# A change to a kernel

A Trainium2 kernel in raw Bass. Each change is traced through the code before it is run; then its result is given, and at the end why.

## The inputs

From the reference program:

~~~python
D_MODEL = 1024
BATCH = 1
SEQ = 256
DEPTH = 1
MLA_HEADS = 8
MLA_NOPE = 64
MLA_ROPE = 32
MLA_QK = MLA_NOPE + MLA_ROPE
MLA_V = 64
MLA_W = MLA_HEADS * MLA_V
MLA_Q_RANK = 256
MLA_KV_RANK = 128
ROPE_THETA = 10000.0
Q_BLOCK = 128
RWKV_HEADS = 8
RWKV_N = 64
RWKV_W = RWKV_HEADS * RWKV_N
DECAY_LORA = 64
AAA_LORA = 64
GATE_LORA = 128
MIX_W = MLA_W + RWKV_W
MLA_IN = MLA_Q_RANK + MLA_KV_RANK + MLA_ROPE
RWKV_IN = 3 * RWKV_W + DECAY_LORA + AAA_LORA + GATE_LORA
IN_W = MLA_IN + RWKV_IN
N_GROUPS = 4
EXPERTS_PER_GROUP = 8
N_EXPERTS = N_GROUPS * EXPERTS_PER_GROUP
TOP_K = 2
D_EXPERT = 256
NORM_EPS = 1e-6
LNX_EPS = 64e-5
DEPTH_2 = 2
A_HEADS = 8
A_NOPE = 64
A_ROPE = 32
A_KV_RANK = 128
A_V_DIM = 64
A_SCALE = (A_NOPE + A_ROPE) ** -0.5
IDX_HEADS = 8
IDX_DIM = 64
TOPK_MAX = 256
B_HEADS = 4
B_QK_DIM = 64
B_V_DIM = 2 * B_QK_DIM
C_HEADS = 16
C_GROUPS = 4
C_HPG = C_HEADS // C_GROUPS
C_DIM = 64
CMP_LEN = 32
CMP_STRIDE = 16
CMP_HIDDEN = 128
SEL_BLOCK = 64
SEL_TOPN = 16
def setup_inputs(seed=0):
    out = dict(first_inputs(seed))
    for name, value in second_inputs(seed + 1).items():
        if name != "x":
            out[name + "_2"] = value
    return out
def setup_inputs(seed=0):
    import zlib
    import numpy as np
    out = dict(_drawn_inputs(seed))
    spreads = {}
    factors = {'g_cq': 3.49,
     'rw_w2': 3.15,
     'rw_k_k': 4.184,
     'rw_k_a': 4.534,
     'rw_lnx_g': 2.893,
     'rw_lnx_b': 3.533,
     'b_group': 5.366,
     'b_expert': 4.38,
     'norm_mix_2': 5.955,
     'norm_ffn_2': 6.47,
     'norm_final_2': 8.102,
     'ev_kv_gain_2': 8.0,
     'ev_lambda_2': 7.837,
     'ev_subln_2': 8.0,
     'od_cmp_pe_2': 15.657}
    for name, (base, spread) in spreads.items():
        noise = np.random.default_rng([zlib.crc32(name.encode()), seed]).standard_normal(out[name].shape)
        drawn = base * np.exp(spread * noise) if base else spread * noise
        out[name] = __import__('jax').numpy.asarray(drawn.astype(out[name].dtype))
    for name, factor in factors.items():
        out[name] = (out[name] * factor).astype(out[name].dtype)
    return out
~~~

## The kernel

This version passes the check below. Parts that the changes do not touch are left out, as marked.

~~~python
from contextlib import ExitStack, nullcontext
import numpy as np
import concourse.bass as bass
from concourse import mybir
ALU = mybir.AluOpType
ACT = mybir.ActivationFunctionType
AX_X = mybir.AxisListType.X
F32 = mybir.dt.float32
BF16 = mybir.dt.bfloat16
F16 = mybir.dt.float16
I32 = mybir.dt.int32
P = 128
SEQ = 256
TT = SEQ // P
# ... lines 15 to 24 left out
MLA_H, MLA_NOPE, MLA_ROPE, MLA_V = 8, 64, 32, 64
MLA_QK = MLA_NOPE + MLA_ROPE
Q_RANK, KV_RANK = 256, 128
MLA_IN = Q_RANK + KV_RANK + MLA_ROPE
RW_H, RW_N = 8, 64
RW_W = RW_H * RW_N
RW_IN = 3 * RW_W + 64 + 64 + 128
IN_W = MLA_IN + RW_IN
N_GROUPS, PER_GROUP = 4, 8
N_EXPERTS = N_GROUPS * PER_GROUP
D_EXPERT = 256
CAP = 32
GROUP = P // CAP
# ... lines 38 to 45 stand in the diff
ODD_SPLITS = [1024] + [256] * 6 + [48]
ODD_IN = sum(ODD_SPLITS)
C_H, C_G, C_DIM = 16, 4, 64
CMP_LEN, CMP_STRIDE = 32, 16
N_CMP = SEQ // CMP_STRIDE - 1
# ... lines 51 to 54 left out
def shape_constants():
# ... lines 56 to 67 left out
    c["pair_rows"] = (t[:, None] // CMP_KEYS == np.arange(P // CMP_KEYS)[None, :]).astype(np.float32)
    half = P // 2
    i, j = t[:, None], t[None, :]
    upto = (i <= j).astype(np.float32) - (i < half)
    before = (i < j).astype(np.float32) - (i < half)
# ... lines 73 to 85 stand in the diff
        inv = (np.float32(10000.0) ** (-np.arange(0, d, 2, dtype=np.float32) / np.float32(d))).astype(np.float32)
        ang = (np.arange(SEQ, dtype=np.float32)[:, None] * inv[None]).astype(np.float32)
        cs = np.concatenate([np.cos(ang.astype(np.float64)), np.sin(ang.astype(np.float64))], axis=1)
        c[f"rope{d}"] = cs.reshape(TT, P, d).transpose(1, 0, 2).reshape(P, TT * d).astype(np.float32)
    c["rank8"] = np.tile(np.arange(8, 0, -1, dtype=np.float32)[None], (P, 1)).astype(np.float32)
# ... lines 91 to 103 left out
class Stage:
    def __init__(self, nc, name, names):
        self.nc, self.name, self.names = nc, name, names
    def __enter__(self):
        self.sems = [self.nc.alloc_semaphore(f"{self.name}_{n}") for n in self.names]
# ... lines 109 to 117 left out
def first_tiles(wt, w, tile, rows="(p c) n -> p c n"):
    wv = w.rearrange(rows, p=P)
    return [(wt[:, s, :, 0:tile], wv[:, :, s * tile:(s + 1) * tile]) for s in range(2)]
def project(nc, name, con, src, width, gain, jobs, normed=True, keep_T=None, split=False, prefetch=(), arrived=None,
# ... lines 122 to 124 left out
    with ExitStack() as ctx:
        sb = lambda n, s, d=F32: ctx.enter_context(nc.sbuf_tensor(f"{name}_{n}", s, d))
# ... lines 127 to 145 left out
        with Stage(nc, name, ["gain_in", "w0_in", "w1_in", "squares", "recips", "rstd", "normed", "turned",
                              "evac_a", "evac_v", "product", "out_a", "out_v", "vlink", "hi_ready",
                              "lo_ready", "prefetched"]) as sems:
            (gain_in, w0_in, w1_in, squares, recips, rstd, normed_ready, turned, evac_a, evac_v,
             product, out_a, out_v, vlink, hi_ready, lo_ready, prefetched) = sems
# ... lines 151 to 327 left out
        sb = lambda n, s, d=F32: ctx.enter_context(nc.sbuf_tensor(f"{name}_{n}", s, d))
        self.nc, self.con, self.src, self.gain, self.w, self.tiles, self.y = nc, con, src, gain, w, tiles, y
# ... lines 330 to 381 left out
        link = Link(dve, self.norm_link)
# ... lines 383 to 424 left out
        at, n = self.tiles[k]
# ... lines 426 to 437 left out
        sb = lambda n, s, d=F32: ctx.enter_context(nc.sbuf_tensor(f"{name}_{n}", s, d))
# ... lines 439 to 441 left out
        S = sb("S", [P, G, ncol])
# ... lines 443 to 571 left out
def swiglu(nc, name, con, hT, n_blocks, w_gate, w_up, w_down, combine, x, weights, arrived, flag=None,
           start=()):
# ... lines 574 to 577 left out
        sb = lambda n, s, d=F32: ctx.enter_context(nc.sbuf_tensor(f"{name}_{n}", s, d))
# ... lines 579 to 750 left out
    turn, at = divmod(n, 3 * GROUP)
    kind, i = divmod(at, GROUP)
    width = D if kind == 2 else D_EXPERT
    into = ring[:, n % RING, :].rearrange("p (c n) -> p c n", n=width)
# ... lines 755 to 759 left out
        sb = lambda n, s: ctx.enter_context(nc.sbuf_tensor("few_" + n, s, F32))
# ... lines 761 to 935 left out
def rope(link, eng, x, cs, tmp):
    p, tt, heads, d = x.shape
    half = d // 2
# ... lines 939 to 950 left out
def mla_prepare(nc, con, feat, qk, k_nope, positions, g_qn, g_kn):
    name = "mla"
    with ExitStack() as ctx:
        sb = lambda n, s, d=F32: ctx.enter_context(nc.sbuf_tensor(f"{name}_{n}", s, d))
# ... lines 955 to 965 left out
        rows = [qk[:, n].rearrange("p t h d -> p (t h) d") for n in range(2)]
        half = [slice(n * TT * MLA_H, (n + 1) * TT * MLA_H) for n in range(2)]
        with Stage(nc, name, ["gains_in", "k_filled", "angles", "sines", "squares", "recips", "rstd", "vlink"]) as sems:
            gains_in, k_filled, angles, sines, squares, recips, rstd, vlink = sems
            with nc.Block(no_gpsimd_drain=True) as block:
# ... lines 971 to 977 left out
                def _(pool):
                    for t in range(TT):
                        part = feat[:, t, Q_RANK + KV_RANK:MLA_IN].unsqueeze(1).broadcast_to([P, MLA_H, MLA_ROPE])
                        nc.gpsimd.tensor_copy(qk[:, 1, t, :, MLA_NOPE:MLA_QK], part).then_inc(k_filled, 1)
# ... lines 982 to 984 left out
                def _(act):
                    nc.scalar.activation(square[:, half[0], :], rows[0], ACT.Square).then_inc(squares, 1)
                    act.wait_ge(k_filled, 2 * TT)
                    nc.scalar.activation(square[:, half[1], :], rows[1], ACT.Square).then_inc(squares, 1)
# ... lines 989 to 994 left out
                def _(dve):
# ... lines 996 to 1003 left out
                    def normalise(n):
                        dve.wait_ge(rstd, n + 1)
                        shape = list(rows[n].shape)
# ... lines 1007 to 1017 left out
                    part = 2 * np.pi
# ... lines 1019 to 1037 left out
        sb = lambda n, s, d=F32: ctx.enter_context(nc.sbuf_tensor(f"{name}_{n}", s, d))
# ... lines 1039 to 1067 left out
    sb = lambda n, s: stack.enter_context(nc.sbuf_tensor(f"rw_{n}", s, F32))
    return sb("prev", [P, TT, RW_IN]), sb("mu", [P, RW_IN]), sb("lora", [P, 2, RW_W]), sb("row", [P, 7, RW_W])
def rwkv_loads(tiles, w):
    prev, mu, lora, row = tiles
# ... lines 1072 to 1075 left out
    return first, vectors
SHIFT = 112
def shifted_rows(tiles, feat):
    prev = tiles[0]
    return [(prev[1:SHIFT + 1, :, :], feat[0:SHIFT, :, :]), (prev[SHIFT + 1:P, :, :], feat[SHIFT:P - 1, :, :]),
# ... lines 1081 to 1090 stand in the diff
    W0, A0, K_K, K_A, R_K, LNX_G, LNX_B = range(7)
    KKT, RT, BBT, KT = range(4)
    prev, mu, lora, row = tiles
    with ExitStack() as ctx:
# ... lines 1095 to 1108 stand in the diff
        bonus = sb("bonus", [P, TT, RW_H])
        carry = sb("carry", [P, HP])
        loraT = sb("loraT", [P, TT, 2, P])
        early = sb("early", [P, 1])
# ... lines 1113 to 1128 stand in the diff
        G_BANK, Z_DECAY, Z_RATE, ENDS = (5, 6), (1, 2), (3, 4), 7
        TURN_BANKS = (0, 5, 6, 7)
# ... lines 1131 to 1160 stand in the diff
                    def turn(t):
                        pe.wait_ge(fed, t + 1)
                        for m in range(HP):
                            for q, x in enumerate((kkd, rd, bd, kd)):
                                ins = T.transpose(pB[:, TURN_BANKS[m], q * P:(q + 1) * P], x[:, t, m * P:(m + 1) * P],
# ... lines 1166 to 1245 stand in the diff
                        for m in range(HP):
                            ins = T.matmul(pB[:, bank, m * P:(m + 1) * P], turned4[:, HP + m, which * P:(which + 1) * P], Z[:, m, :],
                                           start=False, stop=True, skip_group_check=True)
                        return ins
                    def apply_u(t):
                        for h in range(RW_H):
                            ins = T.matmul(pB[:, U_BANK, hs(h)], XT[:, t * RW_H + h, :], rhs[:, t, hs(h)], start=True, stop=True)
# ... lines 1253 to 1259 stand in the diff
                    ones = con["counting"][0:1, P:2 * P]
                    for t in range(TT):
                        for which, banks in ((W0, Z_DECAY), (A0, Z_RATE)):
                            T.matmul(pB[:, banks[t], :], ones, row[0:1, which, :], start=True, stop=False, skip_group_check=True)
                    pe.wait_ge(squashed, 2)
# ... lines 1265 to 1278 left out
                    for t in range(TT):
                        pe.wait_ge(sig_ready, t + 1)
                        T.matmul(pB[:, Z_DECAY[t], :], con["decay_sums"][:, 0:P], sig[:, t, :], start=True, stop=True)\
                            .then_inc(sums, 1)
                    for t in range(TT):
                        pe.wait_ge(a_ready, t + 1)
                        T.matmul(pB[:, Z_RATE[t], :], con["decay_sums"][:, P:2 * P], sig[:, t, :], start=True, stop=True)\
                            .then_inc(sums, 1)
# ... lines 1287 to 1290 left out
                    ins.then_inc(ends, 1)
                    pe.wait_ge(g_out, TT)
                    pe.wait_ge(carried, 1)
                    turn(0)
                    pe.wait_ge(out_a, HP)
                    diagonal_blocks(0)
                    turn(1)
# ... lines 1298 to 1328 stand in the diff
                        ms = slice(m * P, (m + 1) * P)
                        ins = T.matmul(pB[:, S_BANK, ms], bd[:, 0, ms], U[:, 0, ms], start=False, stop=True, skip_group_check=True)
                    ins.then_inc(z_done, 1)
                    read_u(0)
                    pe.wait_ge(z_ready, 1)
                    from_state(R_BANK[1], KKT).then_inc(r_done, 1)
# ... lines 1335 to 1341 stand in the diff
                @block.scalar
                def _(act):
                    copy = lambda o, i, scale=1.0: nc.scalar.activation(o, i, ACT.Copy, scale=scale)
                    act.wait_ge(mixed, 1)
                    nc.scalar.activation(feat[:, :, 1536:1600], feat[:, :, 1536:1600], ACT.Tanh).then_inc(squashed, 1)
                    nc.scalar.activation(feat[:, :, 1664:RW_IN], feat[:, :, 1664:RW_IN], ACT.Sigmoid).then_inc(squashed, 1)
                    for t in range(TT):
                        act.wait_ge(lora_turned, t + 1)
                        copy(loraT[:, t, :, :], pB[:, (0, ENDS)[t], 0:2 * P].rearrange("p (a n) -> p a n", a=2)).then_inc(lora_out, 1)
# ... lines 1351 to 1355 left out
                    for t in range(TT):
                        act.wait_ge(lora_done, TT + t + 1)
                        copy(g[:, t, :], pB[:, G_BANK[t], :]).then_inc(g_out, 1)
                    act.wait_ge(norms, 1)
                    nc.scalar.activation(st[:, 2], st[:, 1], ACT.Sqrt).then_inc(roots, 1)
                    for t in range(TT):
                        act.wait_ge(sums, TT + t + 1)
                        nc.scalar.activation(decay[:, t, :], pB[:, Z_DECAY[t], :], ACT.Exp, scale=-DECAY).then_inc(exps, 1)
                        nc.scalar.activation(undo[:, t, :], pB[:, Z_DECAY[t], :], ACT.Exp, scale=DECAY).then_inc(exps, 1)
                        nc.scalar.activation(before[:, t, :], pB[:, Z_RATE[t], :], ACT.Exp, scale=-DECAY).then_inc(exps, 1)
                    act.wait_ge(ends, 1)
                    nc.scalar.activation(carry[:], pB[:, ENDS, 0:HP], ACT.Exp, scale=-DECAY).then_inc(carried, 1)
# ... lines 1368 to 1375 stand in the diff
                    small(0)
                    for m in range(1, HP, 2):
# ... lines 1378 to 1410 stand in the diff
                    act.wait_ge(r_done, 2)
                    copy(rhs[:, 1, :], pB[:, R_BANK[1], :], -1.0).then_inc(rhs_ready, 1)
                    act.wait_ge(u_done, 2)
                    copy(U[:, 1, :], pB[:, U_BANK, :]).then_inc(u_ready, 1)
# ... lines 1415 to 1418 left out
                def _(dve):
                    link = Link(dve, vlink)
                    vec = nc.vector
                    tt = lambda o, x, z, op=ALU.mult: link(vec.tensor_tensor(o, x, z, op))
                    rows = lambda n: row[:, n, :].unsqueeze(1).broadcast_to([P, TT, RW_W])
                    each = lambda x: x.unsqueeze(2).broadcast_to([P, RW_H, RW_N])
                    def mix(lo, hi, step):
                        x, p = feat[:, :, lo:hi], prev[:, :, lo:hi]
                        if step == 0:
                            tt(p, p, x, ALU.subtract)
                        elif step == 1:
# ... lines 1430 to 1457 stand in the diff
                        dve.wait_ge(y_done, t + 1)
                        link(vec.tensor_reduce(s0, heads1(pB[:, Y_BANK[t], :]), AX_X, ALU.add))
                        link(vec.tensor_scalar(s0, s0, 1.0 / RW_N, None, ALU.mult))
                        link(vec.tensor_tensor(heads1(yt), heads1(pB[:, Y_BANK[t], :]), each(s0), ALU.subtract))
# ... lines 1462 to 1464 left out
                        vec.reciprocal(s2, s1).then_inc(recips, 1)
# ... lines 1466 to 1473 left out
                    mix(3 * RW_W, RW_IN, 2).then_inc(mixed, 1)
# ... lines 1475 to 1481 left out
                    vec.reciprocal(st[:, 1], st[:, 0]).then_inc(norms, 1)
# ... lines 1483 to 1491 left out
                    for t in range(TT):
                        dve.wait_ge(exps, 3 * (t + 1))
# ... lines 1494 to 1496 left out
                        link(vec.tensor_tensor(kd[:, t], k[:, t], undo[:, t], ALU.mult))
                        dve.sem_inc(fed, 1)
                    start_small(0)
                    for m in range(0, HP, 2):
# ... lines 1501 to 1536 stand in the diff
                        ins = vec.tensor_tensor(Z[own, :, own], pB[own, S_BANK, :].rearrange("p (m c) -> p m c", m=HP)[:, :, own],
                                                carry[own, :].unsqueeze(2).broadcast_to([64, HP, 64]), ALU.mult)
                    ins.then_inc(z_ready, 1)
                    for t in range(TT):
                        finish(t)
def route(nc, con, logits, row, scratch, wT, stored, pick, selects, crowded):
    with ExitStack() as ctx:
        sb = lambda n, s, d=F32: ctx.enter_context(nc.sbuf_tensor(f"rt_{n}", s, d))
# ... lines 1545 to 1559 left out
        with Stage(nc, "rt", ["centred", "gap", "exps", "weights", "counted", "turned", "turned_out", "vlink"]) as sems:
            centred, gap, exps, weights, counted, turned, turned_out, vlink = sems
            with nc.Block(no_gpsimd_drain=True) as block:
# ... lines 1563 to 1567 left out
                def _(act):
                    act.wait_ge(centred, 1)
                    nc.scalar.activation(gexp[:], gexp[:], ACT.Exp).then_inc(exps, 1)
                    act.wait_ge(gap, 1)
                    nc.scalar.activation(top[:, E2, :], top[:, E2, :], ACT.Exp).then_inc(exps, 1)
                @block.tensor
                def _(pe):
# ... lines 1575 to 1577 left out
                    sums = [(0, [(earlier, 0)]), (1, [(every, 0), (earlier, 1)]), (2, [(every, 0), (every, 1)])]
# ... lines 1579 to 1586 left out
                    ins.then_inc(turned, 1)
                @block.vector
                def _(dve):
                    link = Link(dve, vlink)
                    tt = lambda o, x, y, op: link(nc.vector.tensor_tensor(o, x, y, op))
# ... lines 1592 to 1603 left out
                    nc.vector.tensor_tensor(gexp[:], groups, over(top[:, M, :], N_GROUPS),
                                            ALU.subtract).then_inc(centred, 1)
# ... lines 1606 to 1610 left out
                    nc.vector.tensor_tensor(top[:, E2, :], top[:, M2, :], top[:, M1, :],
                                            ALU.subtract).then_inc(gap, 1)
                    dve.wait_ge(exps, 1)
                    link(nc.vector.tensor_reduce(top[:, GSUM, :], gexp[:], AX_X, ALU.add))
                    link(nc.vector.reciprocal(top[:, GP, :], top[:, GSUM, :]))
                    dve.wait_ge(exps, 2)
# ... lines 1617 to 1649 left out
        sb = lambda n, s, d=F32: stack.enter_context(nc.sbuf_tensor("ev_" + n, s, d))
# ... lines 1651 to 1655 left out
def even_in(nc, con, x, norm, w_in, y, first, e, low, kv_gain, w_uk, w_uv, lam, subln):
    n_tiles = len(EVEN_TILES)
    with ExitStack() as ctx:
        sb = lambda n, s: ctx.enter_context(nc.sbuf_tensor("ei_" + n, s, F32))
# ... lines 1660 to 1669 left out
        part = lambda at, n, d: heads_of(y[:, :, at:at + n * d], n)
# ... lines 1671 to 1675 left out
        with Stage(nc, "in2", Projection.NAMES + side) as sems:
# ... lines 1677 to 1680 left out
            with nc.Block(no_gpsimd_drain=True) as block:
# ... lines 1682 to 1704 left out
                def _(act):
                    copy = lambda into, source, **how: nc.scalar.activation(into, source, ACT.Copy, **how)
# ... lines 1707 to 1899 left out
def even_attention(nc, con, y, e, low, outT, start):
    units = 8
    with ExitStack() as ctx:
        sb = lambda n, s, d=F32: ctx.enter_context(nc.sbuf_tensor(f"ea_{n}", s, d))
        low_max = sb("low_max", [P, 2, 2, TT])
        den = sb("den", [P, 2, 2, TT])
        part = sb("part", [P, 2, 2, TT])
# ... lines 1907 to 1909 left out
        prod, s, neg, col = sb("prod", [P, 2, 64]), sb("s", [P, 2]), sb("neg", [P, 1]), sb("col", [P, 1])
# ... lines 1911 to 1916 left out
        with Stage(nc, "ea", ["less_ready", "rooted", "spread_out", "sums", "lam_exps", "scored", "least", "exped", "weighed", "probs_turned", "probs_left",
# ... lines 1918 to 1921 left out
            with nc.Block(no_gpsimd_drain=True) as block:
# ... lines 1923 to 1927 left out
                def _(act):
                    def exps(u):
# ... lines 1930 to 2125 left out
        sb = lambda n, s: stack.enter_context(nc.sbuf_tensor("od_" + n, s, F32))
# ... lines 2127 to 2129 left out
def odd_in(nc, con, x, norm, w_in, y, first, o, pe_emb, w1, w2):
    n_tiles = len(ODD_TILES)
    n_cols = C_G * PER_G + 1
    with ExitStack() as ctx:
        sb = lambda n, s: ctx.enter_context(nc.sbuf_tensor("oi_" + n, s, F32))
# ... lines 2135 to 2141 left out
        part = lambda at: heads_of(y[:, :, at:at + C_G * C_DIM], C_G)
# ... lines 2143 to 2146 left out
        with Stage(nc, "in3", Projection.NAMES + side) as sems:
# ... lines 2148 to 2151 left out
            with nc.Block(no_gpsimd_drain=True) as block:
# ... lines 2153 to 2173 left out
                def _(act):
                    copy = lambda into, source, **how: nc.scalar.activation(into, source, ACT.Copy, **how)
# ... lines 2176 to 2317 left out
def sparse_attention(nc, con, y, o, low, outT, start):
# ... lines 2319 to 2321 left out
    with ExitStack() as ctx:
        sb = lambda n, s, d=F32: ctx.enter_context(nc.sbuf_tensor(f"nsa_{n}", s, d))
# ... lines 2324 to 2326 left out
        part = sb("part", [P, 2, 2, TT])
# ... lines 2328 to 2536 left out
BY_CHUNK = "(c p) n -> p c n"
AHEAD = {"in1": 276, "out1": 256, "in2": 248, "out2": 256, "in3": 304, "out3": 256}
def hybrid_kernel(nc, a, out):
# ... lines 2540 to 2544 left out
    with ExitStack() as ctx:
        sb = lambda n, s, d=F32: ctx.enter_context(nc.sbuf_tensor(n, s, d))
# ... lines 2547 to 2549 left out
        con = {n: t[:] for n, t in con_t.items()}
# ... lines 2551 to 2632 left out
        def out_ffn(out_name, w_out, name, layer, start=(), given_T=None):
            with ExitStack() as inner:
# ... lines 2635 to 2637 left out
                weights = tuple(inner.enter_context(nc.sbuf_tensor(f"{name}_w_{n}32", s, F32))
# ... lines 2639 to 2649 left out
            evenT = tuple(even.enter_context(nc.sbuf_tensor(f"evenT_{n}", [P, KC, SEQ], F16)) for n in ("hi", "lo"))
# ... lines 2651 to 2658 left out
            mixT = tuple(odd.enter_context(nc.sbuf_tensor(f"mixT_{n}", [P, PAIRS, SEQ], F16)) for n in ("hi", "lo"))
# ... lines 2660 to 2698 left out
~~~

## The check

Each version is built for the chip and then run in the instruction-level simulator with its race detector on. The run must end, and the outputs must be finite and agree with the reference within bounds. A version can fail by a data race, a semaphore race, a deadlock, NaN or inf, wrong values, a read of memory that it has not written, or a refusal by the build. The simulator fills memory that was never written with NaN and refuses most reads of bytes that still belong to an earlier tile.

## Change 1, to the kernel above

~~~diff
--- before.py
+++ after.py
@@ -38,8 +38,8 @@
 N_SETS = N_EXPERTS // GROUP
 RING = 14
 LNX_EPS = 64e-5
-SMALL = 32
-SMALL_LEVELS = 5
+HALF = 64
+HALF_LEVELS = 5
 EVEN_SPLITS = [512, 256, 128, 32, 512, 64, 8, 512, 512, 512]
 EVEN_IN = sum(EVEN_SPLITS)
 TOP_KEYS = 64
@@ -73,13 +73,12 @@
     c["decay_sums"] = np.concatenate([upto, before], axis=1).astype(np.float32)
     c["decay_ends"] = np.stack([(t >= half), (t < half)], axis=1).astype(np.float32)
     c["chunk_masks"] = np.concatenate([(i <= j), (i < j), (i <= j)], axis=1).astype(np.float32)
-    r, col = i % SMALL, np.arange(SMALL)[None, :]
+    r, col = i % HALF, np.arange(HALF)[None, :]
     lev = []
-    for n in range(SMALL_LEVELS):
+    for n in range(HALF_LEVELS + 1):
         b = 1 << n
         lev.append((r // (2 * b) == col // (2 * b)) & (r % (2 * b) < b) & (col % (2 * b) >= b))
-    turned = (r // 2 == col // 2) & (r % 2 == 1) & (col % 2 == 0)
-    c["small_masks"] = np.concatenate([r == col, turned] + lev, axis=1).astype(np.float32)
+    c["small_masks"] = np.concatenate([r == col] + lev, axis=1).astype(np.float32)
     inv16 = (1.0 / (np.float32(10000.0) ** (np.arange(16, dtype=np.float32) / np.float32(16)))).astype(np.float32)
     c["inv_freq"] = np.tile(inv16[None], (P, 1)).astype(np.float32)
     for d in (32, 64):
@@ -1081,10 +1080,10 @@
             (prev[0:1, 1, :], feat[P - 1:P, 0, :])]
 RW_NAMES = ["first_zero", "mixed", "v_mixed", "squashed", "lora_turned", "lora_out", "lora_done", "sig_ready", "a_ready",
             "g_out", "norms", "roots", "sums", "ends", "exps", "carried", "fed", "turned", "out_a", "out_v", "small_done",
-            "small_out", "off_ready", "xx_new", "w_done", "w_out", "xx_done", "pair_done", "at_out", "masked", "x_copied",
-            "xt_copied", "x32_a", "x32_v", "half_out", "final_x", "cleared", "r_done", "rhs_ready", "u_done", "u_ready",
+            "small_out", "off_v", "off_p", "x_new", "xt_new", "w_done", "w_out", "x_done", "pair_done", "pair_out", "masked",
+            "xt_half", "half_done", "half_out", "last_done", "final_x", "cleared", "r_done", "rhs_ready", "u_done", "u_ready",
             "z_done", "z_ready", "y_done", "recips", "y_roots", "vlink"]
-COMPACT_LEVELS = SMALL_LEVELS - 1
+V_LEVELS = 2
 def rwkv(nc, con, feat, out, tiles, constants_in, shifted):
     HT = RW_H * TT
     HP = RW_H // 2
@@ -1095,14 +1094,10 @@
         sb = lambda n, s: ctx.enter_context(nc.sbuf_tensor(f"rw_{n}", s, F32))
         sig, a, g = sb("sig", [P, TT, RW_W]), sb("a", [P, TT, RW_W]), sb("g", [P, TT, RW_W])
         kkd, rd, bd, kd = (sb(n, [P, TT, RW_W]) for n in ("kkd", "rd", "bd", "kd"))
-        work = sb("work", [P, HT * 3 * P])
+        work = sb("work", [P, HT * 4 * P])
         turned4 = sb("turned4", [P, TT * HP, 4 * P])
-        AT = sb("AT", [P, HT, P])
         XT = sb("XT", [P, HT, P])
-        Xh = sb("Xh", [P, HT, 64])
-        XX = sb("XX", [P, TT, 2, RW_H, SMALL])
-        Ws = sb("Ws", [P, TT, RW_H, SMALL])
-        ATs = sb("ATs", [P, TT, RW_H, SMALL])
+        X64, XT64, A64, Ws = (sb(n, [P, TT, RW_H, HALF]) for n in ("X64", "XT64", "A64", "Ws"))
         Z = sb("Z", [P, HP, P])
         st = sb("st", [P, 3, TT, RW_H])
         lnx = sb("lnx", [P, 4, TT, RW_H])
@@ -1113,16 +1108,15 @@
         pB = ctx.enter_context(nc.psum_tensor("rw_pB", [P, 8, 512], F32))
         wide = lambda n: work[:, n * TT * RW_W:(n + 1) * TT * RW_W].rearrange("p (t n) -> p t n", t=TT)
         decay, undo, before, tmp = (wide(n) for n in range(4))
-        EBF = work[:].rearrange("p (n c) -> p n c", n=HT)
-        off = [a[:].rearrange("p t n -> p (t n)"), rd[:].rearrange("p t n -> p (t n)")]
-        off = [x.rearrange("p (k h c) -> p k h c", k=COMPACT_LEVELS, h=RW_H) for x in off]
-        W64 = mu[:, 0:TT * RW_W].rearrange("p (t h c) -> p t h c", t=TT, h=RW_H)
+        AEBF = work[:].rearrange("p (n c) -> p n c", n=HT)
+        off = [x[:].rearrange("p k (h c) -> p k h c", h=RW_H) for x in (a, rd)]
         rhs, U, sq = sig, lora, kkd
         added, y = prev[:, :, 0:RW_W], prev[:, :, RW_W:2 * RW_W]
         rk = y
         r, k, v = (feat[:, :, n * RW_W:(n + 1) * RW_W] for n in range(3))
-        tri = con["small_masks"].rearrange("p (n c) -> p n c", c=SMALL)
-        quad = lambda i: slice(SMALL * i, SMALL * (i + 1))
+        tri = con["small_masks"].rearrange("p (n c) -> p n c", c=HALF)
+        level_mask = lambda n: tri[:, 2 + n:3 + n].broadcast_to([P, RW_H, HALF])
+        half = lambda i: slice(HALF * i, HALF * (i + 1))
         heads = lambda x: x.rearrange("p t (h d) -> p t h d", h=RW_H)
         heads1 = lambda x: x.rearrange("p (h d) -> p h d", h=RW_H)
         hs = lambda h: slice(h * RW_N, (h + 1) * RW_N)
@@ -1131,30 +1125,36 @@
         SMALL_BANKS = ((1, 3), (2, 4))
         W_BANK, X_BANK, PAIR_BANKS = (5, 7), (6, 0), ((1, 2), (3, 4))
         R_BANK, Y_BANK, S_BANK, U_BANK = (1, 2), (3, 4), 5, 7
-        bank_heads = lambda b, lo=0: pB[:, b, lo:lo + RW_H * SMALL].rearrange("p (h c) -> p h c", h=RW_H)
-        bank_both = lambda b: pB[:, b, :].rearrange("p (a h c) -> p a h c", a=2, h=RW_H)
         bank_64 = lambda b: pB[:, b, :].rearrange("p (h c) -> p h c", h=RW_H)
-        small_of = lambda t, e: pB[:, SMALL_BANKS[t][e], 0:2 * HP * SMALL].rearrange("p (a m c) -> p a m c", a=2, m=HP)
-        paired = lambda x: x.rearrange("p a (m e) c -> p a m e c", e=2)
+        small_of = lambda t, e: pB[:, SMALL_BANKS[t][e], 0:HP * HALF].rearrange("p (m c) -> p m c", m=HP)
         with Stage(nc, "rw", RW_NAMES) as sems:
             (first_zero, mixed, v_mixed, squashed, lora_turned, lora_out, lora_done, sig_ready, a_ready, g_out, norms, roots,
-             sums, ends, exps, carried, fed, turned, out_a, out_v, small_done, small_out, off_ready, xx_new, w_done, w_out,
-             xx_done, pair_done, at_out, masked, x_copied, xt_copied, x32_a, x32_v, half_out, final_x, cleared, r_done,
+             sums, ends, exps, carried, fed, turned, out_a, out_v, small_done, small_out, off_v, off_p, x_new, xt_new, w_done,
+             w_out, x_done, pair_done, pair_out, masked, xt_half, half_done, half_out, last_done, final_x, cleared, r_done,
              rhs_ready, u_done, u_ready, z_done, z_ready, y_done, recips, y_roots, vlink) = sems
             with nc.Block(no_gpsimd_drain=True) as block:
                 @block.gpsimd
                 def _(pool):
                     pool.wait_ge(*shifted)
                     nc.gpsimd.memset(prev[0:1, 0, :], 0.0).then_inc(first_zero, 1)
-                    nc.gpsimd.memset(XT[:], 0.0)
-                    nc.gpsimd.memset(Xh[:], 0.0)
+                    nc.gpsimd.memset(XT[:, :, 0:64], 0.0)
                     nc.gpsimd.memset(Z[:], 0.0).then_inc(cleared, 1)
-                    pool.wait_ge(cleared, 1)
-                    for t in range(TT):
-                        own = slice(t * RW_H, (t + 1) * RW_H)
-                        pool.wait_ge(xx_new, TT * (COMPACT_LEVELS + 1) - (TT - 1 - t))
-                        for i in (2, 3, 0, 1):
-                            nc.gpsimd.tensor_copy(XT[quad(i), own, quad(i)], XX[quad(i), t, 1, :, :]).then_inc(xt_copied, 1)
+                    def offset(t, n):
+                        pool.wait_ge(w_done, TT * (n - 2) + t + 1)
+                        nc.gpsimd.tensor_tensor(off[t][:, n % 2], A64[:, t], level_mask(n), ALU.mult).then_inc(off_p, 1)
+                    def mask(t, m):
+                        pool.wait_ge(pair_out, TT * m + t + 1)
+                        for e in range(2):
+                            own = AEBF[:, t * RW_H + 2 * m + e, P:4 * P]
+                            ins = nc.gpsimd.tensor_tensor(own, own, con["chunk_masks"], ALU.mult)
+                        ins.then_inc(masked, 1)
+                    pool.wait_ge(small_out, 2 * TT)
+                    for m in range(HP):
+                        for t in range(TT):
+                            mask(t, m)
+                        if V_LEVELS + m < HALF_LEVELS:
+                            for t in range(TT):
+                                offset(t, V_LEVELS + m)
                 @block.tensor
                 def _(pe):
                     T = nc.tensor
@@ -1166,80 +1166,65 @@
                                                   con["identity"])
                             ins.then_inc(turned, 1)
                     def part(t, h, q, lo=0, n=P):
-                        half = 64 * (h % 2)
-                        return turned4[half:half + 64, t * HP + h // 2, q * P + lo:q * P + lo + n]
+                        return turned4[half(h % 2), t * HP + h // 2, q * P + lo:q * P + lo + n]
                     def diagonal_blocks(t):
                         for m in range(HP):
-                            for which, (x, z) in enumerate(((KKT, BBT), (BBT, KKT))):
-                                for i in range(4):
-                                    for e in range(2):
-                                        ins = T.matmul(small_of(t, e)[quad(i), which, m, :], part(t, 2 * m + e, x, SMALL * i, SMALL),
-                                                       part(t, 2 * m + e, z, SMALL * i, SMALL), start=True, stop=True)
+                            for i in range(2):
+                                for e in range(2):
+                                    ins = T.matmul(small_of(t, e)[half(i), m, :], part(t, 2 * m + e, BBT, HALF * i, HALF),
+                                                   part(t, 2 * m + e, KKT, HALF * i, HALF), start=True, stop=True)
                         ins.then_inc(small_done, 1)
                     def level_w(t, n):
-                        pe.wait_ge(xx_new, TT * n + t + 1)
-                        pe.wait_ge(off_ready, 2 * t + (1 if n == 0 else 2))
+                        pe.wait_ge(x_new, TT * n + t + 1)
+                        if n < V_LEVELS:
+                            pe.wait_ge(off_v, TT * n + t + 1)
+                        else:
+                            pe.wait_ge(off_p, TT * (n - V_LEVELS) + t + 1)
                         for h in range(RW_H):
-                            for i in range(4):
-                                ins = T.matmul(bank_heads(W_BANK[t])[quad(i), h, :], off[t][quad(i), n, h, :],
-                                               XX[quad(i), t, 0, h, :], start=True, stop=True)
+                            for i in range(2):
+                                ins = T.matmul(bank_64(W_BANK[t])[half(i), h, :], off[t][half(i), n % 2, h, :], X64[half(i), t, h, :],
+                                               start=True, stop=True)
                         ins.then_inc(w_done, 1)
                     def level_x(t, n):
                         pe.wait_ge(w_out, TT * n + t + 1)
+                        pe.wait_ge(xt_new, TT * n + t + 1)
                         for h in range(RW_H):
-                            for i in range(4):
-                                T.matmul(bank_both(X_BANK[t])[quad(i), 1, h, :], Ws[quad(i), t, h, :],
-                                         XX[quad(i), t, 1, h, :], start=True, stop=True)
-                            for i in range(4):
-                                ins = T.matmul(bank_both(X_BANK[t])[quad(i), 0, h, :], XX[quad(i), t, 1, h, :],
-                                               Ws[quad(i), t, h, :], start=True, stop=True)
-                        ins.then_inc(xx_done, 1)
+                            for i in range(2):
+                                ins = T.matmul(bank_64(X_BANK[t])[half(i), h, :], XT64[half(i), t, h, :], Ws[half(i), t, h, :],
+                                               start=True, stop=True)
+                        ins.then_inc(x_done, 1)
+                    def half_xt(t):
+                        for h in range(RW_H):
+                            for i in range(2):
+                                ins = T.matmul(bank_64(W_BANK[t])[half(i), h, :], Ws[half(i), t, h, :], XT64[half(i), t, h, :],
+                                               start=True, stop=True)
+                        ins.then_inc(half_done, 1)
                     def pair(t, m):
                         if m == 0:
-                            pe.wait_ge(xx_new, TT)
                             pe.wait_ge(small_out, 2 * TT)
                         else:
-                            pe.wait_ge(masked, TT * (m - 1) + t + 1)
+                            pe.wait_ge(pair_out, TT * (m - 1) + t + 1)
                         for x, at in ((BBT, 0), (KT, 2 * P)):
                             for e in range(2):
                                 ins = T.matmul(pB[:, PAIR_BANKS[t][e], at:at + 2 * P], part(t, 2 * m + e, x),
                                                part(t, 2 * m + e, KKT, 0, 2 * P), start=True, stop=True)
                         ins.then_inc(pair_done, 1)
-                    def block32_w(t):
-                        pe.wait_ge(xx_new, TT * COMPACT_LEVELS + t + 1)
-                        pe.wait_ge(at_out, TT * HP)
+                    def last_w(t):
+                        pe.wait_ge(x_new, TT * HALF_LEVELS + t + 1)
+                        pe.wait_ge(xt_half, 2 * (t + 1))
                         for h in range(RW_H):
-                            for j in (0, 2):
-                                ins = T.matmul(bank_heads(W_BANK[t])[quad(j + 1), h, :], AT[quad(j), t * RW_H + h, quad(j + 1)],
-                                               XX[quad(j), t, 0, h, :], start=True, stop=True)
+                            ins = T.matmul(bank_64(W_BANK[t])[half(1), h, :], AEBF[half(0), t * RW_H + h, 64:P], X64[half(0), t, h, :],
+                                           start=True, stop=True)
                         ins.then_inc(w_done, 1)
-                    def block32_x(t):
-                        pe.wait_ge(w_out, TT * COMPACT_LEVELS + t + 1)
+                    def last_x(t):
+                        pe.wait_ge(half_out, t + 1)
                         for h in range(RW_H):
-                            for j in (0, 2):
-                                ins = T.matmul(bank_both(X_BANK[t])[quad(j), 1, h, :], Ws[quad(j + 1), t, h, :],
-                                               XX[quad(j + 1), t, 1, h, :], start=True, stop=True)
-                            ins = T.matmul(bank_both(X_BANK[t])[quad(1), 0, h, :], XX[quad(1), t, 1, h, :],
-                                           Ws[quad(1), t, h, :], start=True, stop=True)
-                        ins.then_inc(xx_done, 1)
-                    def block64_w(t):
-                        pe.wait_ge(x_copied, 2 * (t + 1))
-                        pe.wait_ge(x32_a, 2 * (t + 1))
-                        for h in range(RW_H):
-                            n = t * RW_H + h
-                            ins = T.matmul(bank_64(W_BANK[t])[64:P, h, :], AT[0:64, n, 64:P], Xh[0:64, n, :], start=True, stop=True)
-                        ins.then_inc(w_done, 1)
-                    def block64_x(t):
-                        pe.wait_ge(half_out, t + 1)
-                        pe.wait_ge(xt_copied, 4 * t + 2)
-                        pe.wait_ge(x32_v, t + 1)
-                        for h in range(RW_H):
-                            n = t * RW_H + h
-                            ins = T.matmul(bank_64(X_BANK[t])[0:64, h, :], W64[64:P, t, h, :], XT[64:P, n, 64:P], start=True, stop=True)
-                        ins.then_inc(xx_done, 1)
+                            ins = T.matmul(bank_64(X_BANK[t])[half(0), h, :], Ws[half(1), t, h, :], XT[half(1), t * RW_H + h, 64:P],
+                                           start=True, stop=True)
+                        ins.then_inc(last_done, 1)
                     def read_v(t, bank, which, stop):
                         for h in range(RW_H):
-                            ins = T.matmul(pB[:, bank, hs(h)], EBF[:, t * RW_H + h, which * P:(which + 1) * P], v[:, t, hs(h)],
+                            ins = T.matmul(pB[:, bank, hs(h)], AEBF[:, t * RW_H + h, which * P:(which + 1) * P], v[:, t, hs(h)],
                                            start=(h == 0), stop=stop, skip_group_check=True)
                         return ins
                     def from_state(bank, which):
@@ -1253,7 +1238,7 @@
                         ins.then_inc(u_done, 1)
                     def read_u(t):
                         for h in range(RW_H):
-                            ins = T.matmul(pB[:, Y_BANK[t], hs(h)], EBF[:, t * RW_H + h, 0:P], U[:, t, hs(h)],
+                            ins = T.matmul(pB[:, Y_BANK[t], hs(h)], AEBF[:, t * RW_H + h, P:2 * P], U[:, t, hs(h)],
                                            start=False, stop=True, skip_group_check=True)
                         ins.then_inc(y_done, 1)
                     pe.wait_ge(*constants_in)
@@ -1298,31 +1283,30 @@
                     pe.wait_ge(out_a, HP + HP // 2)
                     pe.wait_ge(out_v, HP // 2)
                     diagonal_blocks(1)
-                    for n in range(COMPACT_LEVELS):
+                    for n in range(HALF_LEVELS):
                         for t in range(TT):
                             level_w(t, n)
-                            pair(t, n)
+                            if n < HP:
+                                pair(t, n)
                         for t in range(TT):
                             level_x(t, n)
+                            if n == HALF_LEVELS - 1:
+                                half_xt(t)
+                    pe.wait_ge(v_mixed, 1)
+                    pe.wait_ge(masked, TT * HP)
+                    read_v(0, R_BANK[0], 2, True).then_inc(r_done, 1)
                     for t in range(TT):
-                        block32_w(t)
-                    pe.wait_ge(masked, TT * HP)
-                    pe.wait_ge(v_mixed, 1)
-                    read_v(0, R_BANK[0], 1, True).then_inc(r_done, 1)
+                        last_w(t)
+                    read_v(1, R_BANK[1], 2, False)
                     for t in range(TT):
-                        block32_x(t)
-                    read_v(1, R_BANK[1], 1, False)
+                        last_x(t)
                     for t in range(TT):
-                        block64_w(t)
-                        read_v(t, Y_BANK[t], 2, False)
-                    for t in range(TT):
-                        block64_x(t)
+                        read_v(t, Y_BANK[t], 3, False)
                     for m in range(HP):
                         ms = slice(m * P, (m + 1) * P)
                         T.matmul(pB[:, S_BANK, ms], kd[:, 0, ms], v[:, 0, ms], start=(m == 0), stop=False, skip_group_check=True)
                     pe.wait_ge(rhs_ready, 1)
                     pe.wait_ge(final_x, 1)
-                    pe.wait_ge(xt_copied, 4)
                     apply_u(0)
                     pe.wait_ge(u_ready, 1)
                     for m in range(HP):
@@ -1335,7 +1319,6 @@
                     from_state(Y_BANK[1], RT)
                     pe.wait_ge(rhs_ready, 2)
                     pe.wait_ge(final_x, 2)
-                    pe.wait_ge(xt_copied, 8)
                     apply_u(1)
                     pe.wait_ge(u_ready, 2)
                     read_u(1)
@@ -1368,8 +1351,7 @@
                     def small(t):
                         act.wait_ge(small_done, t + 1)
                         for e in range(2):
-                            copy(ATs[:, t].rearrange("p (m e) c -> p m e c", e=2)[:, :, e, :],
-                                 small_of(t, e)[:, 1]).then_inc(small_out, 1)
+                            copy(A64[:, t].rearrange("p (m e) c -> p m e c", e=2)[:, :, e, :], small_of(t, e)).then_inc(small_out, 1)
                     for u in range(HP):
                         act.wait_ge(turned, u + 1)
                         copy(turned4[:, u, :], pB[:, TURN_BANKS[u], :]).then_inc(out_a, 1)
@@ -1378,33 +1360,20 @@
                         act.wait_ge(turned, HP + m + 1)
                         copy(turned4[:, HP + m, :], pB[:, TURN_BANKS[m], :]).then_inc(out_a, 1)
                     small(1)
-                    for n in range(COMPACT_LEVELS):
+                    for n in range(HALF_LEVELS):
                         for t in range(TT):
                             act.wait_ge(w_done, TT * n + t + 1)
-                            copy(Ws[:, t], bank_heads(W_BANK[t])).then_inc(w_out, 1)
-                            act.wait_ge(pair_done, TT * n + t + 1)
-                            for e in range(2):
-                                ins = copy(AT[:, t * RW_H + 2 * n + e, :], pB[:, PAIR_BANKS[t][e], 0:P])
-                            ins.then_inc(at_out, 1)
-                    for t in range(TT):
-                        act.wait_ge(w_done, TT * COMPACT_LEVELS + t + 1)
-                        copy(Ws[:, t], bank_heads(W_BANK[t])).then_inc(w_out, 1)
-                    act.wait_ge(cleared, 1)
-                    for t in range(TT):
-                        own = slice(t * RW_H, (t + 1) * RW_H)
-                        for i in range(2):
-                            copy(Xh[quad(i), own, quad(i)], XX[quad(i), t, 0, :, :]).then_inc(x_copied, 1)
+                            copy(Ws[:, t], bank_64(W_BANK[t])).then_inc(w_out, 1)
+                            if n < HP:
+                                act.wait_ge(pair_done, TT * n + t + 1)
+                                for e in range(2):
+                                    ins = copy(AEBF[:, t * RW_H + 2 * n + e, :], pB[:, PAIR_BANKS[t][e], :])
+                                ins.then_inc(pair_out, 1)
                     act.wait_ge(r_done, 1)
                     copy(rhs[:, 0, :], pB[:, R_BANK[0], :], -1.0).then_inc(rhs_ready, 1)
                     for t in range(TT):
-                        own = slice(t * RW_H, (t + 1) * RW_H)
-                        act.wait_ge(xx_done, TT * COMPACT_LEVELS + t + 1)
-                        copy(Xh[quad(1), own, quad(0)], bank_both(X_BANK[t])[quad(1), 0], -1.0).then_inc(x32_a, 1)
-                        copy(XT[quad(0), own, quad(1)], bank_both(X_BANK[t])[quad(0), 1], -1.0).then_inc(x32_a, 1)
-                    act.wait_ge(v_mixed, 1)
-                    for t in range(TT):
-                        act.wait_ge(w_done, TT * (COMPACT_LEVELS + 1) + t + 1)
-                        copy(W64[64:P, t], bank_64(W_BANK[t])[64:P]).then_inc(half_out, 1)
+                        act.wait_ge(w_done, TT * HALF_LEVELS + t + 1)
+                        copy(Ws[half(1), t], bank_64(W_BANK[t])[half(1)]).then_inc(half_out, 1)
                     nc.scalar.activation(early[:], carry[:, 0:1], ACT.Sqrt)
                     act.wait_ge(u_done, 1)
                     copy(U[:, 0, :], pB[:, U_BANK, :]).then_inc(u_ready, 1)
@@ -1430,28 +1399,33 @@
                             tt(p, p, mu[:, lo:hi].unsqueeze(1).broadcast_to([P, TT, hi - lo]))
                         else:
                             return vec.tensor_tensor(x, x, p, ALU.add)
+                    def offset(t, n):
+                        vec.tensor_tensor(off[t][:, n], A64[:, t], level_mask(n), ALU.mult).then_inc(off_v, 1)
                     def start_small(t):
-                        for e in range(2):
-                            dve.wait_ge(small_out, 2 * t + e + 1)
-                            ins = vec.tensor_tensor(paired(XX[:, t])[:, :, :, e, :], small_of(t, e),
-                                                    tri[:, 1:3].unsqueeze(2).broadcast_to([P, 2, HP, SMALL]), ALU.mult)
-                        link(ins)
-                        vec.tensor_tensor(XX[:, t], tri[:, 0:1].unsqueeze(1).broadcast_to([P, 2, RW_H, SMALL]), XX[:, t],
-                                          ALU.subtract).then_inc(xx_new, 1)
-                        for lo, hi in ((0, 1), (1, COMPACT_LEVELS)):
-                            shape = [P, hi - lo, RW_H, SMALL]
-                            vec.tensor_tensor(off[t][:, lo:hi], ATs[:, t].unsqueeze(1).broadcast_to(shape),
-                                              tri[:, 3 + lo:3 + hi].unsqueeze(2).broadcast_to(shape), ALU.mult)\
-                                .then_inc(off_ready, 1)
-                    def mask(t, m):
-                        dve.wait_ge(at_out, TT * m + t + 1)
-                        for e in range(2):
-                            ins = vec.tensor_tensor(EBF[:, t * RW_H + 2 * m + e, :], pB[:, PAIR_BANKS[t][e], P:4 * P],
-                                                    con["chunk_masks"], ALU.mult)
-                        ins.then_inc(masked, 1)
+                        dve.wait_ge(small_out, 2 * (t + 1))
+                        tt(XT64[:, t], A64[:, t], tri[:, 1:2].broadcast_to([P, RW_H, HALF]))
+                        ins = vec.tensor_tensor(XT64[:, t], tri[:, 0:1].broadcast_to([P, RW_H, HALF]), XT64[:, t], ALU.subtract)
+                        ins.then_inc(xt_new, 1)
+                        dve.wait_ge(xt_new, t + 1)
+                        flip(X64, XT64, t).then_inc(x_new, 1)
+                        offset(t, 0)
+                    def flip(into, x, t):
+                        return vec.transpose(into[:, t].rearrange("p h c -> p (h c)"), x[:, t].rearrange("p h c -> p (h c)"))
                     def update(t, n):
-                        dve.wait_ge(xx_done, TT * n + t + 1)
-                        vec.tensor_tensor(XX[:, t], XX[:, t], bank_both(X_BANK[t]), ALU.subtract).then_inc(xx_new, 1)
+                        dve.wait_ge(x_done, TT * n + t + 1)
+                        vec.tensor_tensor(X64[:, t], X64[:, t], bank_64(X_BANK[t]), ALU.subtract).then_inc(x_new, 1)
+                        dve.wait_ge(x_new, TT * (n + 1) + t + 1)
+                        flip(XT64, X64, t).then_inc(xt_new, 1)
+                    def update_half(t):
+                        own = slice(t * RW_H, (t + 1) * RW_H)
+                        dve.wait_ge(x_done, TT * (HALF_LEVELS - 1) + t + 1)
+                        vec.tensor_tensor(X64[half(0), t], X64[half(0), t], bank_64(X_BANK[t])[half(0)], ALU.subtract)\
+                            .then_inc(x_new, 1)
+                        dve.wait_ge(cleared, 1)
+                        dve.wait_ge(half_done, t + 1)
+                        for i in (1, 0):
+                            vec.tensor_tensor(XT[half(i), own, half(i)], XT64[half(i), t], bank_64(W_BANK[t])[half(i)],
+                                              ALU.subtract).then_inc(xt_half, 1)
                     def finish(t):
                         yt = y[:, t, :]
                         s0, s1, s2, s3 = (lnx[:, n, t] for n in range(4))
@@ -1501,36 +1475,36 @@
                         dve.wait_ge(turned, HP + m + 1)
                         vec.tensor_copy(turned4[:, HP + m, :], pB[:, TURN_BANKS[m], :]).then_inc(out_v, 1)
                     start_small(1)
-                    for n in range(COMPACT_LEVELS):
+                    for n in range(1, V_LEVELS):
                         for t in range(TT):
-                            mask(t, n)
+                            offset(t, n)
+                    for n in range(HALF_LEVELS):
                         for t in range(TT):
-                            update(t, n)
+                            if n < HALF_LEVELS - 1:
+                                update(t, n)
+                            else:
+                                update_half(t)
                         if n == 0:
                             mix(2 * RW_W, 3 * RW_W, 0)
+                        elif n == 1:
                             mix(2 * RW_W, 3 * RW_W, 1)
-                        elif n == 1:
+                        elif n == 2:
                             link(mix(2 * RW_W, 3 * RW_W, 2))
                             dve.sem_inc(v_mixed, 1)
+                        elif n == 3:
                             tt(rk, r, k)
-                        elif n == 2:
-                            tt(rk, rk, rows(R_K))
-                            link(vec.tensor_reduce(bonus[:], heads(rk), AX_X, ALU.add))
-                    tt(heads(added), heads(v), bonus[:].unsqueeze(3).broadcast_to([P, TT, RW_H, RW_N]))
-                    dve.wait_ge(cleared, 1)
+                    tt(rk, rk, rows(R_K))
+                    link(vec.tensor_reduce(bonus[:], heads(rk), AX_X, ALU.add))
                     for t in range(TT):
                         own = slice(t * RW_H, (t + 1) * RW_H)
-                        dve.wait_ge(xx_done, TT * COMPACT_LEVELS + t + 1)
-                        vec.tensor_scalar(XT[quad(2), own, quad(3)], bank_both(X_BANK[t])[quad(2), 1], -1.0, None,
-                                          ALU.mult).then_inc(x32_v, 1)
+                        dve.wait_ge(last_done, t + 1)
+                        vec.tensor_scalar(XT[half(0), own, half(1)], bank_64(X_BANK[t])[half(0)], -1.0, None, ALU.mult)\
+                            .then_inc(final_x, 1)
+                    tt(heads(added), heads(v), bonus[:].unsqueeze(3).broadcast_to([P, TT, RW_H, RW_N]))
                     tt(added, added, rows(LNX_B), ALU.add)
-                    for t in range(TT):
-                        own = slice(t * RW_H, (t + 1) * RW_H)
-                        dve.wait_ge(xx_done, TT * (COMPACT_LEVELS + 1) + t + 1)
-                        vec.tensor_scalar(XT[0:64, own, 64:P], bank_64(X_BANK[t])[0:64], -1.0, None, ALU.mult)\
-                            .then_inc(final_x, 1)
                     tt(added, added, g[:])
                     tt(g[:], g[:], rows(LNX_G))
+                    dve.wait_ge(cleared, 1)
                     dve.wait_ge(z_done, 1)
                     for lo in (0, 64):
                         own = slice(lo, lo + 64)
~~~

### Trace

1. Hunks in diff order.
- Constants: `SMALL` 32 becomes `HALF` 64. `small_masks` becomes identity plus six level masks, 7×64 columns instead of 7×32.
- Names: new semaphores `off_v`, `off_p`, `x_new`, `xt_new`, `x_done`, `pair_out`, `xt_half`, `half_done`, `last_done`; `V_LEVELS = 2`.
- Buffers: `work` grows to `HT*4*P`; `AT`, `Xh`, `XX`, `ATs` go; `X64`, `XT64`, `A64`, `Ws` are [P,2,8,64]; `AEBF` views `work`; `off` has two slots per t in `a` and `rd`; `W64` goes.
- Pool: now clears `XT[:, :, 0:64]` and `Z`, then masks `AEBF` and makes offsets for levels 2 to 4.
- PE: 64-wide blocks, `half_xt`, `last_w`, `last_x`.
- ACT: copies `A64`, `Ws` and whole pair banks.
- DVE: 32×32 transposes in `flip`, `update_half`, two offset levels, one last block, and v mixing moved to later levels.

2. Names. `RW_NAMES` and the unpacked tuple list the new semaphores in the same order, from `off_v, off_p, x_new, xt_new, w_done` to `last_done, final_x, cleared`. No name shifts.

3. Masks. `tri[:, 0]` is identity and `tri[:, 1]` is b=1. `level_mask(n)` is `tri[:, 2 + n]`, so levels 0..4 use b=2, 4, 8, 16, 32. The last index is 6, and seven blocks exist. The initial step consumes b=1 and the cross block of 64 is left to `last_w`/`last_x`, so all seven doublings to 128 are covered.

4. Algebra. `diagonal_blocks` gives BBT.T @ KKT, the upper matrix Aᵀ, in `A64`. `XT64` = I − Aᵀ·mask, and `X64` is its flip. `level_w` forms off.T @ X = A X; `level_x` forms XT64.T @ Ws = X A X; `update` subtracts it. Signs agree.

5. Does `vec.transpose` transpose 64×64 blocks? The Trainium skill's Vector engine page says VectorE transposes independent 32×32 blocks only, so off-diagonal 32-blocks would not swap places. After the start, X is block-diagonal at size 2; after levels 0..3 at 4, 8, 16, 32. All nonzeros therefore lie in diagonal 32-blocks at every flip. Level 4, which fills 32..64, uses `update_half` with no flip. Its transpose comes from `half_xt`: Ws.T @ XT64 = (X A X)ᵀ. The limitation is avoided exactly.

6. Start counts. `start_small(t)` waits `small_out` 2(t+1), links its first `XT64` write through `tt`, increments `xt_new`, waits `xt_new, t + 1`, then flips into `X64` with `x_new`. Both counters reach 2. `update(t,0)` brings `x_new` to 3, 4, waits for that value and flips. After n=3 both stand at 10; `update_half` takes `x_new` to 11, 12. `level_w(t,4)` waits 9, 10, `level_x(t,4)` waits `xt_new` 9, 10, and `last_w` waits 11, 12.

7. Does `update_half` read `XT64` without a wait on its own flip? It waits `x_done` 9 or 10, which follows `level_x(t,4)`, itself held by `xt_new` 9 or 10. The flip has completed by then.

8. Offsets. DVE increments run (0,0), (1,0), (0,1), (1,1), matching `off_v, TT*n + t + 1`. Pool writes level 2 into slot 0 after `w_done` 1 or 2, level 3 into slot 1 after 3 or 4, level 4 into slot 0 after 5 or 6. Those are the completions of the last reads of each slot. `off_p` goes 1..6, and the PE waits 1+t, 3+t, 5+t. `off[1]` lies in `rd`, but `start_small(1)` follows `small_done` 2, behind every transpose of `rd` on the PE.

9. Could Pool and PE wait on each other? Pool needs `pair_out` 1, 2 before offset 2; these come from level 0. Offset 3 needs `pair_out` 4 from level 1, and offset 4 needs 6 from level 2. Masking m=3 needs 8 from level 3. Each precedes the level that consumes the offset. After level 4 the PE waits `masked` 8 and `v_mixed`; DVE signals the latter after level 2. No cycle forms.

10. PSUM. `SMALL_BANKS` are read only by ACT now, so `pair(t,0)` waiting `small_out` 4 replaces the removed `xx_new` wait. Later pairs wait `pair_out` of the same t before rewriting its two banks. `half_xt` writes bank 5 or 7 after `level_x` waited for ACT's copy through `w_out`. `last_w` rewrites it only after `xt_half` 2(t+1), so DVE has finished reading. `last_x` rewrites bank 6 or 0 after `x_new` 11/12. Bank 5 (`S_BANK`) and bank 7 (`U_BANK`) are reused after both `half_out` waits. R and Y banks start after `masked` 8, which implies ACT's last pair copy.

11. `Ws` reuse. ACT rewrites it at level n after `w_done`, behind the preceding `level_x` on the PE; TensorE matmuls complete in program order, per the Trainium skill's TensorE page. At the end `w_done` 11/12 also follows `half_xt`.

12. `AEBF`. The pair banks hold [B·KK, B·R, K·KK, K·R]. ACT copies all 512 columns; Pool masks P:4P with the 384-column `chunk_masks`. `read_u` takes P:2P, `read_v` takes 2 and 3. Columns 0:P stay unmasked, but `last_w` reads only rows 0:64, columns 64:P, wholly above the diagonal. Pool touches SBUF only. Its constants are ordered through `small_out`, ACT, the PE and `constants_in`.

13. Is every byte of `XT` written before `apply_u`? Rows 64:128, columns 0:64 come from the memset; both diagonal halves come from `update_half` after `cleared`; rows 0:64, columns 64:128 come from the `final_x` write. `last_x` computes Ws[half1].T @ XT22, the transpose of X22 A21 X11, and DVE negates it. `apply_u(t)` waits `final_x` t+1, so the removed `xt_copied` waits have no remaining writer to guard. The removed ACT wait on `cleared` guarded ACT's writes to `Xh`, now gone, and to `XT`, which ACT no longer writes.

14. DVE tail. `tt(rk, r, k)` runs at level 3, the R_K product after the loop, and `bonus` is linked before `added` uses it. `v` is mixed in steps at levels 0, 1, 2, linked before `sem_inc(v_mixed, 1)`. Dropping ACT's `v_mixed` wait is harmless because `mu` is no longer reused as `W64`.

15. Operands and space. Matmul operands share partition start 0 or 64, and outputs start at 0 or 64. The DVE subtractions have at most one PSUM input each. The Trainium skill does not say outright that a 4-byte VectorE transpose is legal, which remains a small risk. Removed buffers are 20480 bytes per partition; added are 16384 + 8192, plus 896 for masks, net 4992. Printed `rwkv` buffers and tiles come to about 147 KB. The remaining tenants are left out, so no total can be formed.

16. Weighing: no unordered access, unmet wait or wrong index was found. The riskiest new access is `update_half` reading `W_BANK` and `XT64` before `last_w` reuses the bank; `pe.wait_ge(xt_half, 2 * (t + 1))` closes it. Residual doubt lies in unseen SBUF use and the fp32 transpose. The version is expected to pass.

Verdict before the run: it passes the check (chance of passing: 83 in 100).

### Result

The version passed the check. It also gave the right result on a Trainium2 chip.

## Why change 1 passed

A near version failed with a data race:

~~~text
RaceCondition: Serialization hazard (Pool instruction with Q7 core 0 writing SBUF partitions 64-79 then Pool instruction with Q7 core 4 writing SBUF partitions 64-79): the earlier instruction is Pool instruction #43 and engine Pool is only synchronized with Pool instructions through #41 when the current instruction issues; two Q7 cores both reading, or both writing, the same 16 SBUF partitions at the same time can corrupt data and hang the Pool engine (seen on trn2 hardware). Make the Pool engine wait for the earlier instruction's completion before it issues the current one.
Earlier instruction:
[cut]
~~~

From that version to this one:

~~~diff
--- before.py
+++ after.py
@@ -1138,5 +1138,5 @@
                     pool.wait_ge(*shifted)
                     nc.gpsimd.memset(prev[0:1, 0, :], 0.0).then_inc(first_zero, 1)
-                    nc.gpsimd.memset(XT[64:P, :, 0:64], 0.0)
+                    nc.gpsimd.memset(XT[:, :, 0:64], 0.0)
                     nc.gpsimd.memset(Z[:], 0.0).then_inc(cleared, 1)
                     def offset(t, n):
@@ -1422,4 +1422,5 @@
                         vec.tensor_tensor(X64[half(0), t], X64[half(0), t], bank_64(X_BANK[t])[half(0)], ALU.subtract)\
                             .then_inc(x_new, 1)
+                        dve.wait_ge(cleared, 1)
                         dve.wait_ge(half_done, t + 1)
                         for i in (1, 0):
~~~

It holds because all three Pool memsets now start at partition 0: `prev[0:1, 0, :]`, `XT[:, :, 0:64]` and `Z[:]`. No wait stands between them, so safety rests on each Q7 core keeping the same partitions. Core 4 serves 64-79 in both full-height memsets, and each core does its own shares in order.

The near version had `memset(XT[64:P, :, 0:64], 0.0)`. Cores count from the operand's start partition, so core 0 wrote 64-79. The following `memset(Z[:], 0.0)` gave those partitions to core 4, which need not wait for core 0. The message names exactly these cores and partitions; its instruction text is cut, so the pair is likely, not printed. The rule comes from the message. The Trainium skill's GPSIMD page adds that consecutive Pool instructions are no barrier between cores. The kernel before the change cleared `XT[:]`, `Xh[:]` and `Z[:]`, all from 0.

The taller memset now also covers rows 0:64, columns 0:64, which `update_half` writes with `i = 0`. The added `dve.wait_ge(cleared, 1)` orders that write after the clear. The version without only that wait was not run.

The trace in hindsight. The forecast was right, but the nearest risk was never raised. Step 13 came closest: it closed the `XT` bytes and named `cleared`, which does protect the diagonal half. It did not ask which Q7 core writes which partitions in the back-to-back memsets, and step 12 tested Pool only for memory and order against other engines. Step 16's riskiest access, the `W_BANK` reuse, is indeed closed by `xt_half`. The recounts hold: 20480 bytes removed, 24576 + 896 added, net 4992; `x_new` ends at 12. The result settles step 15's doubts: the build found the space, and the version with the fp32 transpose gave the right result on the chip.

To carry over. When a change narrows or moves the partition range of a Pool instruction, compare start partitions with the neighbouring Pool instructions on the same partitions; if they differ, look for a completion wait between them. When a clear grows instead, recheck the other engines that write the added bytes.
